# A change to a kernel

A Trainium2 kernel in Tile. Each change is traced through the code before it is run; then its result is given, and at the end why.

## The inputs

From the reference program:

~~~python
D_MODEL = 1024
BATCH = 1
SEQ = 256
DEPTH = 1
CHUNK = 64
N_META = 16
ATT_HEADS = 8
HEAD_DIM = 64
ATT_WIDTH = ATT_HEADS * HEAD_DIM
Q_BLOCK = 128
SSM_WIDTH = D_MODEL // 2
SSM_GROUP = 16
SSM_GROUPS = SSM_WIDTH // SSM_GROUP
SSM_STATE = 64
N_EXPERTS = 32
TOP_K = 4
D_EXPERT = D_MODEL
SWIGLU_LIMIT = 7.0
SWIGLU_ALPHA = 1.702
LN_EPS = 1e-5
DEEPNORM_ALPHA = (2.0 * DEPTH) ** 0.25
DEEPNORM_BETA = (8.0 * DEPTH) ** -0.25
Q_OFF = 0
K_OFF = Q_OFF + ATT_WIDTH
V_OFF = K_OFF + ATT_WIDTH
F_OFF = V_OFF + ATT_WIDTH
U_OFF = F_OFF + ATT_HEADS
GA_OFF = U_OFF + SSM_WIDTH
GB_OFF = GA_OFF + D_MODEL
IN_COLS = GB_OFF + D_MODEL
kernel_name = "hybrid_fox_s5_moe_deepnorm"
~~~

The reference program's inputs, by name, type and shape:

~~~text
x: float32 [1, 256, 1024]
meta: float32 [16, 1024]
ln_in_g: float32 [1024]
ln_in_b: float32 [1024]
w_in: float32 [1, 1024, 4104]
b_f: float32 [1, 8]
w_up_a: float32 [1, 512, 1024]
w_up_b: float32 [1, 512, 1024]
w_o: float32 [1, 1024, 1024]
ssm_a_re: float32 [1, 32, 64]
ssm_a_im: float32 [1, 32, 64]
ssm_log_dt: float32 [1, 32]
ssm_b_re: float32 [1, 32, 64, 16]
ssm_b_im: float32 [1, 32, 64, 16]
ssm_c_re: float32 [1, 32, 16, 64]
ssm_c_im: float32 [1, 32, 16, 64]
ssm_d: float32 [1, 32, 16]
w_glu: float32 [1, 512, 512]
b_glu: float32 [1, 512]
ln1_g: float32 [1, 1024]
ln1_b: float32 [1, 1024]
w_router: float32 [1, 1024, 32]
b_router: float32 [1, 32]
w_gate: float32 [1, 32, 1024, 1024]
b_gate: float32 [1, 32, 1024]
w_up: float32 [1, 32, 1024, 1024]
b_up: float32 [1, 32, 1024]
w_down: float32 [1, 32, 1024, 1024]
b_down: float32 [1, 32, 1024]
ln2_g: float32 [1, 1024]
ln2_b: float32 [1, 1024]
~~~

## The kernel

This version passes the check below. Parts that the changes do not touch are left out, as marked.

~~~python
import math
from contextlib import ExitStack
import concourse.bass as bass
import concourse.tile as tile
from concourse import mybir
from concourse.masks import make_identity
from concourse._compat import with_exitstack
F32 = mybir.dt.float32
F32R = mybir.dt.float32r
BF16 = mybir.dt.bfloat16
I32 = mybir.dt.int32
U32 = mybir.dt.uint32
AF = mybir.ActivationFunctionType
ALU = mybir.AluOpType
AX = mybir.AxisListType
PSUM = bass.MemoryType.PSUM
ENG = mybir.EngineType
P = 128
D = 1024
KD = D // P
SEQ = 256
NMETA = 16
T = SEQ + NMETA
NH = 8
DH = 64
NG = 32
NC_ = 16
NS = 64
NPAIR = NG // 2
NE = 32
NWA, NWB, NWC = 4, 7, 4
NLEV = 9
HP = 120
CH = T // 2
M0 = NMETA // 2
TOPK = 4
CAP = 64
EPS = 1e-5
ALPHA = 2.0 ** 0.25
MAGIC = 12582912.0
NEG = -3.0e38
V_OFF, F_OFF, U_OFF, GA_OFF, GB_OFF, IN_COLS = 1024, 1536, 1544, 2056, 3080, 4104
@with_exitstack
def hybrid_trunk_kernel(ctx: ExitStack, tc: tile.TileContext, x, meta, ln_in_g, ln_in_b, w_in, b_f,
# ... lines 45 to 48 left out
    V, S, G, TE = nc.vector, nc.scalar, nc.gpsimd, nc.tensor
    def dump(name, ap):
        if dbg and name in dbg:
            nc.gpsimd.dma_start(dbg[name], ap)
    def bc(ap, axis, n):
        a = ap.unsqueeze(axis)
        shape = list(a.shape)
        shape[axis] = n
        return a.broadcast_to(shape)
    x2 = x.rearrange("b t d -> (b t) d")
    out2 = out.rearrange("b t d -> (b t) d")
    const = ctx.enter_context(tc.tile_pool(name="const", bufs=1))
    keep = ctx.enter_context(tc.tile_pool(name="keep", bufs=1))
    wA = ctx.enter_context(tc.tile_pool(name="wA", bufs=NWA))
    front, scan, att = ExitStack(), ExitStack(), ExitStack()
    ps = front.enter_context(tc.tile_pool(name="ps", bufs=6, space=PSUM))
    fk = ctx.enter_context(tc.tile_pool(name="fk", bufs=1, side="right"))
    sp = scan.enter_context(tc.tile_pool(name="sp", bufs=1, side="right"))
    psb = scan.enter_context(tc.tile_pool(name="psb", bufs=1, space=PSUM))
    ap_ = att.enter_context(tc.tile_pool(name="ap", bufs=1, side="right"))
    order = ExitStack()
    order.enter_context(tc.manual_schedule(engines={ENG.PE, ENG.SP}))
    def pst(cols, dt=F32, rows=P):
        t = ps.tile([P, 512], F32, name="ps", tag="ps")
        return t[:rows, :cols]
    xall = ap_.tile([P, 2, D], F32, name="xall", tag="pr1")
    xt = [xall[:, i] for i in range(2)]
    mt = ap_.tile([P, D], F32, name="mt", tag="pr0")
    ident = const.tile([P, P], F32, name="ident")
# ... lines 78 to 80 left out
    prow0 = sp.tile([P, P], F32, name="prow0", tag="y", bufs=1)
    prow = sp.tile([P, P], F32, name="prow")
    prow2 = sp.tile([P, P], F32, name="prow2", tag="ya", bufs=1)
    ldt = sp.tile([16, 2], F32, name="ldt")
    def slab(src, kt, parts=2):
        n = src.shape[1] // 2
        src = src.rearrange("(k p) n -> p k n", p=P)
        vs = []
        for i in range(2):
            v_ = wA.tile([P, 2048], F32, name="w", tag="w")[:, :kt * n].rearrange("p (k n) -> p k n", n=n)
            nc.sync.dma_start(v_, src[:, :, i * n:(i + 1) * n])
            vs.append(v_)
        return vs
    def wslice(c0):
        return slab(w_in[0, :, c0:c0 + 512], KD)
    for n in range(2):
        nc.sync.dma_start(xt[0][:, n * 512:(n + 1) * 512], x2[0:P, n * 512:(n + 1) * 512])
# ... lines 98 to 109 left out
    wf = sp.tile([P, KD, NH], F32, name="wf")
# ... lines 111 to 115 left out
    bt = [ap_.tile([P, NPAIR, NC_], F32, name=f"bt{i}", tag="pT", bufs=4) for i in range(2)]
    for t_, a in zip(bt, (b_re, b_im)):
        nc.sync.dma_start(t_, a.rearrange("l (j g) p c -> (l g p) j c", g=2))
    ctt = ap_.tile([P, 2, 4, NS], F32, name="ctt", tag="vmz")
# ... lines 120 to 123 left out
    wr = sp.tile([P, KD, NE], F32, name="wr")
    brow = sp.tile([1, NE], F32, name="brow")
    nc.sync.dma_start(wr, w_router[0].rearrange("(k p) n -> p k n", p=P))
    nc.sync.dma_start(brow, b_router)
    identb = ap_.tile([P, P], BF16, name="identb")
    identr = const.tile([P, P], F32R, name="identr")
    cmask = ap_.tile([P, P], BF16, name="cmask")
    ones = const.tile([P, T], F32, name="ones")
    warm = const.tile([P, 1], F32, name="warm")
    S.activation(warm, ident[:, 0:1], AF.Identity)
    S.copy(identr, ident)
    wfp = ap_.tile([P, KD, P], F32, name="wfp", tag="vn")
    bz = sp.tile([P, 4, 2, 224], F32, name="bz")
    qA = keep.tile([P, NH, SEQ], F32, name="qA", tag="gate0")
    kA = keep.tile([P, NH, T], F32, name="kA", tag="gate1")
    wrg = keep.tile([P, KD, NE], F32, name="wrg")
    rsum = keep.tile([P, 2 * NE], F32, name="rsum")
    iot = const.tile([P, CAP], F32, name="iot")
    ioe = const.tile([P, NE], F32, name="ioe")
    tri = const.tile([P, P], BF16, name="tri")
    onesb = const.tile([P, P], BF16, name="onesb")
    def rsqrt_steps(y, hv):
        r = hv.shape[0]
        ti = const.tile([P, 1], I32, name="nti", tag="nti", bufs=3)[:r]
        t = const.tile([P, 1], F32, name="nt", tag="nt", bufs=3)[:r]
        yield V.tensor_single_scalar(ti, hv.bitcast(I32), 1, ALU.logical_shift_right)
        yield V.tensor_scalar(y.bitcast(I32), ti, -1.0, float(0x5F3759DF - (1 << 22) - (1 << 31)),
                              op0=ALU.mult, op1=ALU.add)
        for _ in range(3):
            yield V.scalar_tensor_tensor(t, y, hv, y, op0=ALU.mult, op1=ALU.mult)
            yield V.scalar_tensor_tensor(y, t, -1.5, y, op0=ALU.add, op1=ALU.mult)
    def norm_steps(halves_, res, eps=EPS):
        r = halves_[0].shape[0]
        rs, nm, mv = (t_[:r] for t_ in res)
        st = const.tile([P, 2, 6], F32, name="st", tag="st", bufs=3)[:r]
        va = const.tile([P, 1], F32, name="va", tag="va", bufs=3)[:r]
        for c, h_ in enumerate(halves_):
            yield V.bn_stats(st[:, c], h_)
        yield V.bn_aggr(mv, st)
        yield V.tensor_scalar(va, mv[:, 1:2], eps, 0.5, op0=ALU.add, op1=ALU.mult)
        yield from rsqrt_steps(rs, va)
        yield V.scalar_tensor_tensor(nm, mv[:, 0:1], -1.0, rs, op0=ALU.mult, op1=ALU.mult)
    def norm_tiles():
        return [const.tile([P, n], F32, name=t_, tag=t_, bufs=5) for t_, n in (("rs", 1), ("nm", 1), ("mv", 2))]
    def steps(n, *gens):
        gens = list(gens)
        while gens and n != 0:
            n -= 1
            gens = [g for g in gens if next(g, None) is not None]
    pcol0 = sp.tile([P, 16], F32, name="pcol0")
    pcol = keep.tile([P, NROW], F32, name="pcol")
    pcol2 = keep.tile([P, 16], F32, name="pcol2")
    hTh = fk.tile([P, KD, T], F32R, name="hTh", tag="hTh")
    hTl = fk.tile([P, KD, T], F32R, name="hTl", tag="hTl")
    def col(r, n=1):
        return pcol[:, r:r + n]
    def col2(r, n=1):
        return pcol2[:, r:r + n]
    def lo(eng, dst, full, hi):
        eng.tensor_sub(dst, full, hi.bitcast(F32))
    whs = fk.tile([P, 4, 512], F32R, name="whs", tag="whs")
    wls = fk.tile([P, 4, 512], F32R, name="wls", tag="wls")
    piece = [0]
    def halves(views, w=P, low=True, hi=()):
        out = []
        with tc.high_priority(offset=HP):
            for v_, eng in views:
# ... lines 191 to 194 left out
                if eng in hi:
                    V.tensor_copy(wh, v_)
                else:
                    S.copy(wh, v_)
                if low:
                    lo(eng, wl, v_, wh)
                out += [(wh[:, k], wl[:, k]) for k in range(nk)] if low else [(wh, wl)]
        return out
    def mm3(pt, lh, ll, rh, rl, first, last):
        TE.matmul(pt, lh, rh, start=first, stop=False)
        TE.matmul(pt, lh, rl, start=False, stop=False)
        TE.matmul(pt, ll, rh, start=False, stop=last)
    def project(w, j, n0, n1):
        v_ = w[j // 2][:, :, (j % 2) * P:(j % 2 + 1) * P]
        hl = halves([(v_[:, 0:4], V), (v_[:, 4:8], G)])
        pt = pst(n1 - n0)
        for k in range(KD):
            mm3(pt, *hl[k], hTh[:, k, n0:n1], hTl[:, k, n0:n1], k == 0, k == KD - 1)
        return pt
    uT = sp.tile([P, 4, T], F32, name="uT")
    def u_tile(j):
        return S.copy(uT[:, j], project(wu, j, 0, T))
    res = [norm_tiles() for _ in range(3)]
    gens = [norm_steps([t_[:, 0:512], t_[:, 512:]], r_) for t_, r_ in zip(xt, res)]
    sq = sp.tile([NMETA, D], F32, name="sq", tag="E", bufs=2)
    with tc.manual_schedule(engines={ENG.DVE, ENG.Activation, ENG.Pool}):
# ... lines 221 to 226 left out
        S.copy(pcol0, pp)
        rs_m, nm_m, sm = (t_[:NMETA] for t_ in res[2])
        va_m = const.tile([P, 1], F32, name="va", tag="va", bufs=3)[:NMETA]
        S.activation(sq, mt[:NMETA], AF.Identity, accum_out=sm[:, 0:1])
        steps(4, gens[0])
        V.tensor_scalar_mul(nm_m, sm[:, 0:1], -1.0 / D)
        S.activation(sq, mt[:NMETA], AF.Square, bias=nm_m, accum_out=sm[:, 1:2])
        steps(4, gens[1], gens[0])
        steps(4, gens[0], gens[1])
        V.tensor_scalar(va_m, sm[:, 1:2], 0.5 / D, 0.5 * EPS, op0=ALU.mult, op1=ALU.add)
        g = rsqrt_steps(rs_m, va_m)
        steps(-1, gens[0], gens[1], g)
        V.tensor_mul(nm_m, nm_m, rs_m)
        xn = S.activation(xt[0], xt[0], AF.Identity, scale=res[0][0], bias=res[0][1])
        pp = pst(NROW)
        TE.transpose(pp, prow[:NROW], ident[:NROW, :NROW])
        V.tensor_copy(pcol, pp)
        w0 = halves([(wu[0][:, 0:4, 0:P], V), (wu[0][:, 4:8, 0:P], G)], low=False)
        for n in range(2):
            ns = slice(n * 512, n * 512 + 512)
            V.tensor_scalar(xt[1][:, ns], xt[1][:, ns], res[1][0], res[1][1], op0=ALU.mult, op1=ALU.add)
            G.tensor_scalar(mt[:NMETA, ns], mt[:NMETA, ns], res[2][0][:NMETA], res[2][1][:NMETA],
                            op0=ALU.mult, op1=ALU.add)
        lo(V, w0[0][1], wu[0][:, 0:4, 0:P], w0[0][0])
        lo(G, w0[1][1], wu[0][:, 4:8, 0:P], w0[1][0])
        for k in range(KD):
            pt = pst(T)
            ks = slice(k * P, (k + 1) * P)
            for i in range(2):
                TE.transpose(pt[:, NMETA + i * P:NMETA + (i + 1) * P], xt[i][:, ks], ident)
            TE.transpose(pt[:, 0:NMETA], mt[:NMETA, ks], ident[:NMETA, :NMETA])
            hf_ = sp.tile([P, T], F32, name="hf_", tag="p2", bufs=3)
            eng = G if k in (1, 3, 5) else V
            S.activation(hf_, pt, AF.Identity, scale=pcol0[:, k:k + 1], bias=pcol0[:, 8 + k:9 + k])
            if eng is G:
                G.tensor_scalar(hTh[:, k], hf_, 1.0, 1.0, op0=ALU.mult, op1=ALU.mult)
            else:
                V.tensor_copy(hTh[:, k], hf_)
            lo(eng, hTl[:, k], hf_, hTh[:, k])
# ... lines 266 to 278 left out
        G.tensor_scalar(identb, ident, 1.0, 1.0, op0=ALU.mult, op1=ALU.mult)
        G.memset(cmask, 0.0)
        G.affine_select(out=cmask, in_=cmask, compare_op=ALU.is_ge, fill=NEG, base=0,
                        pattern=[[-1, P]], channel_multiplier=1)
        G.iota(iot, pattern=[[1, CAP]], base=1, channel_multiplier=0, allow_small_or_imprecise_dtypes=True)
        G.iota(ioe, pattern=[[1, NE]], base=0, channel_multiplier=0, allow_small_or_imprecise_dtypes=True)
        G.memset(tri, 1.0)
        G.affine_select(out=tri, in_=tri, compare_op=ALU.is_gt, fill=0.0, base=0,
                        pattern=[[1, P]], channel_multiplier=-1)
        G.memset(onesb, 1.0)
    def pt16(name):
        return sp.tile([P, NPAIR], F32, name=name)
    def texp(dst, src, tag):
        a, n, b = (pt16(f"{tag}{i}") for i in range(3))
        ni = sp.tile([P, NPAIR], I32, name=f"{tag}i")
# ... lines 294 to 314 left out
    pw2 = sp.tile([P, NLEV], F32, name="pw2")
    for i in range(NLEV):
        G.memset(pw2[:, i:i + 1], float(2 ** i))
    def reduce_2pi(dst, src, n):
        V.tensor_scalar(n, src, 1.0 / (2 * math.pi), MAGIC, op0=ALU.mult, op1=ALU.add)
        V.tensor_scalar_add(n, n, -MAGIC)
        V.scalar_tensor_tensor(dst, n, -C1, src, op0=ALU.mult, op1=ALU.add)
        V.scalar_tensor_tensor(dst, n, -C2, dst, op0=ALU.mult, op1=ALU.add)
        V.scalar_tensor_tensor(dst, n, -C3, dst, op0=ALU.mult, op1=ALU.add)
    reduce_2pi(hf, th, nn)
    NW = NLEV * NPAIR
    aw, nw, hw, h2, sn, cs = (sp.tile([P, NW], F32, name=n, tag=t_, bufs=b_) for n, t_, b_ in
# ... lines 327 to 335 left out
        V.scalar_tensor_tensor(sn, sn, c, h2, op0=ALU.add, op1=ALU.mult)
    V.scalar_tensor_tensor(sn, sn, 1.0, hw, op0=ALU.add, op1=ALU.mult)
    V.tensor_scalar_mul(cs, h2, -1.0 / f(14))
    for c in (1.0 / f(12), -1.0 / f(10), 1.0 / f(8), -1.0 / f(6), 1.0 / f(4), -1.0 / f(2)):
        V.scalar_tensor_tensor(cs, cs, c, h2, op0=ALU.add, op1=ALU.mult)
    V.tensor_scalar_add(cs, cs, 1.0)
    ew = sp.tile([P, 2, NW], F32, name="ew")
# ... lines 343 to 347 left out
    are, aim = col(R_ARE, 16), col(R_AIM, 16)
# ... lines 349 to 365 left out
    bb = sp.tile([P, 4, NPAIR, NC_], F32, name="bb")
    q1 = ap_.tile([P, NPAIR, NC_], F32, name="q1", tag="pT", bufs=4)
    q2 = ap_.tile([P, NPAIR, NC_], F32, name="q2", tag="pT", bufs=4)
# ... lines 369 to 375 left out
    msk = sp.tile([P, 2], F32, name="msk")
# ... lines 377 to 379 left out
    cT = [sp.tile([P, 512], F32, name=f"cT{i}") for i in range(2)]
    for i in range(2):
        cz = sp.tile([P, 4, 2, NS], F32, name="cz", tag="E", bufs=2)
        for g2 in range(2):
            V.tensor_scalar(cz[:, :, g2], ct[i], msk[:, g2:g2 + 1], 1.0 if i == 0 else -1.0,
                            op0=ALU.mult, op1=ALU.mult)
        pt = pst(512)
# ... lines 387 to 389 left out
    cL = [sp.tile([P, NPAIR, 32], F32, name=f"cL{i}") for i in range(2)]
    ct0, ct1 = (t_.rearrange("p (j c) -> p j c", c=32) for t_ in cT)
    for o, x0, x1, op in ((0, ct0, ct1, ALU.add), (1, ct1, ct0, ALU.subtract)):
        q3 = sp.tile([P, NPAIR, 32], F32, name="q3", tag="E", bufs=2)
# ... lines 394 to 397 left out
    E0 = sp.tile([P, 2, NPAIR, 16], F32, name="E0")
    def double(eng, E, n, m, lev, j0, nj):
        c0 = (lev + 1) * NPAIR + j0
        lc, ls = (bc(ew[:, i, c0:c0 + nj], 2, m).unsqueeze(1).broadcast_to([P, 2, nj, m]) for i in range(2))
        tmp = sp.tile([P, 512], F32, name="etmp", tag="etmp")[:, :2 * nj * m].rearrange("p (r j n) -> p r j n", r=2, j=nj)
        eng.tensor_mul(E[:, :, :, n:n + m], E[:, :, :, 0:m], lc)
        eng.tensor_mul(tmp, E[:, :, :, 0:m], ls)
        eng.tensor_sub(E[:, 0, :, n:n + m], E[:, 0, :, n:n + m], tmp[:, 1])
        eng.tensor_add(E[:, 1, :, n:n + m], E[:, 1, :, n:n + m], tmp[:, 0])
# ... lines 407 to 409 left out
    def tables(q):
        E = sp.tile([P, 2, 4, CH], F32, name="E", tag="E", bufs=2)
        j0 = 4 * q
        S.copy(E[:, :, :, 0:16], E0[:, :, j0:j0 + 4])
        n, lev = 16, 4
        while n < CH:
            m = min(n, CH - n)
            double(V, E, n, m, lev, j0, 4)
            n, lev = n + m, lev + 1
        Es[q] = E
    Ws, pys = {}, {}
    Ms = {}
    def scan_b(u):
        q, j0, h = u // 2, 2 * u, u % 2
        for g2 in range(2):
            r = slice(g2 * NS, (g2 + 1) * NS)
            G.tensor_scalar(bz[r, :, :, 96 + 16 * g2:112 + 16 * g2], bb[r, :, j0:j0 + 2], 1.0, 1.0,
                            op0=ALU.mult, op1=ALU.mult)
        bT = sp.tile([P, 4, 2, P], F32, name="bT", tag="bT", bufs=2)
        if h == 0:
            Ms[q] = pst(P)
        for o in range(0, 4, 2):
            pt = pst(512)
            for i in range(2):
                for jj in range(2):
                    c = (2 * i + jj) * P
                    c0 = 96 - 64 * h - 32 * jj
                    TE.transpose(pt[:, c:c + P], bz[:, o + i, jj, c0:c0 + P], ident)
            S.copy(bT[:, o:o + 2].rearrange("p a b n -> p (a b n)"), pt)
        for jj in range(2):
            c0, j = 96 - 64 * h - 32 * jj, j0 + jj
            for i in range(2):
                TE.matmul(Ms[q][:, 64 * h + 32 * jj:64 * h + 32 * jj + 32], bz[:, 2 + i, jj, c0:c0 + P],
                          cT[i][:, 32 * j:32 * j + 32], start=i == 0, stop=i == 1)
        if h == 1:
            M = sp.tile([P, P], F32, name="M", tag="M", bufs=2)
            S.copy(M, Ms[q])
            Ms[q] = M
        W = sp.tile([P, 2, 2, CH], F32, name="W", tag="p1", bufs=3)
        Ws[u] = W, bT
    def scan_u(u):
        q, h = u // 2, u % 2
        E, (W, bT) = Es[q], Ws[u]
        pb = psb.tile([P, 2, 512], F32, name="pb", tag="pb")
# ... lines 454 to 460 left out
        p2 = sp.tile([P, 2, 2, CH], F32, name="p2", tag="p2", bufs=3)
# ... lines 462 to 469 left out
        p2 = sp.tile([P, 2, 2, CH], F32, name="p2", tag="p2", bufs=3)
# ... lines 471 to 474 left out
    y2T = fk.tile([P, 4, SEQ], F32, name="y2T", tag="y2T", bufs=1)
    y2hl = keep.tile([P, 2, 4, SEQ], F32R, name="y2hl", tag="acc")
    y2h, y2l = y2hl[:, 0], y2hl[:, 1]
    def scan_out(u):
# ... lines 479 to 481 left out
        py = pys[q]
        W = Ws[u][0]
        for jj in range(2):
            j = 2 * u + jj
            r = 64 * h + 32 * jj
            for o, c_ in ((0, [t_[:, j] for t_ in cL]), (1, [t_[:, 32 * j:32 * j + 32] for t_ in cT])):
                for i in range(2):
                    TE.matmul(py[r:r + 32, o * P:(o + 1) * P], c_[i], W[:, jj, i, M0 - 1 + o:M0 - 1 + o + P],
                              start=o == 0 and i == 0, stop=o == 1 and i == 1, skip_group_check=True)
        if h == 1:
            TE.matmul(py[:, :P], Ms[q], uT[:, q, NMETA::2], start=False, stop=True, skip_group_check=True)
            y = sp.tile([P, T], F32, name="y", tag="y", bufs=1)[:, :SEQ]
            ya = sp.tile([P, T], F32, name="ya", tag="ya", bufs=1)[:, :SEQ]
# ... lines 495 to 500 left out
            V.tensor_mul(ya, ya, y)
            S.activation(ya, ya, AF.Tanh, scale=math.sqrt(2.0 / math.pi))
            V.scalar_tensor_tensor(y2T[:, q], ya, 1.0, y, op0=ALU.add, op1=ALU.mult)
            S.copy(y2h[:, q], y2T[:, q])
# ... lines 505 to 508 left out
    wsum = sp.tile([P, 2, NE], F32, name="wsum")
# ... lines 510 to 519 left out
    fx = sp.tile([P, T], F32, name="fx", tag="y", bufs=1)
    fa = sp.tile([P, T], F32, name="fa", tag="ya", bufs=1)
    Ft = ap_.tile([P, T], F32, name="Ft")
    V.tensor_scalar_add(fx, pt, col2(R_BF))
    V.scalar_tensor_tensor(fa, fx, -1.0, fx, op0=ALU.mult, op1=ALU.min)
    S.activation(fa, fa, AF.Exp)
    S.activation(fa, fa, AF.Ln, bias=1.0)
    V.scalar_tensor_tensor(fx, fx, 0.0, fa, op0=ALU.min, op1=ALU.subtract)
    V.tensor_tensor_scan(Ft, ones, fx, 0.0, ALU.mult, ALU.add)
    for par, (ba, b2) in enumerate(((64, 96), (0, 32))):
# ... lines 530 to 534 left out
    def k_tile(j):
        pt = project(wk, j, 0, T)
        S.copy(kA[0:64, 2 * j], pt[0:64])
        S.copy(kA[64:128, 2 * j + 1], pt[64:128])
    def q_tile(j):
        pt = project(wq, j, NMETA, T)
        S.mul(qA[0:64, 2 * j], pt[0:64], 0.125)
        S.mul(qA[64:128, 2 * j + 1], pt[64:128], 0.125)
    vT = ap_.tile([P, 4, T], F32, name="vT")
    def v_tile(j):
        S.copy(vT[:, j], project(wv, j, 0, T))
# ... lines 546 to 563 left out
    pr = [ap_.tile([P, NH, NMETA + (i + 1) * P], F32, name=f"pr{i}", tag=f"pr{i}") for i in range(2)]
    def scores(h):
        for i in range(2):
            n = NMETA + (i + 1) * P
            sc = pst(n)
            TE.matmul(sc, qA[:, h, i * P:(i + 1) * P], kA[:, h, :n], start=True, stop=False)
            TE.matmul(sc[:, n - P:], identb, cmask, start=False, stop=True)
            sm = ap_.tile([P, 3], F32, name="sm", tag="sm", bufs=4)
            V.reduce_max(sm[:, 0:1], sc, AX.X, negate=True)
            S.activation(pr[i][:, h], sc, AF.Exp, bias=sm[:, 0:1], accum_out=sm[:, 1:2])
            V.reciprocal(sm[:, 2:3], sm[:, 1:2])
            S.mul(pr[i][:, h], pr[i][:, h], sm[:, 2:3])
# ... lines 576 to 598 left out
    vmz = ap_.tile([P, 4, P], F32, name="vmz", tag="vmz")
# ... lines 600 to 604 left out
    vm = ap_.tile([P, 512], F32, name="vm")
    vn = ap_.tile([P, 2, 512], F32, name="vn", tag="vn")
# ... lines 607 to 614 left out
    pm = ap_.tile([P, SEQ], F32, name="pm")
    pt = pst(SEQ)
    for i in range(2):
        pmc = ap_.tile([P, NH, NMETA], F32, name="pmc", tag="pmc", bufs=2)
# ... lines 619 to 621 left out
    yahl = keep.tile([P, 2, 4, SEQ], F32R, name="yahl", tag="z1")
    yah, yal = yahl[:, 0], yahl[:, 1]
    def values(j):
        pa = pst(SEQ)
        pTs = []
        for g in range(2):
# ... lines 628 to 632 left out
            pT = ap_.tile([P, 384], F32, name="pT", tag="pT", bufs=4)
# ... lines 634 to 642 left out
            TE.matmul(pa[g * 64:g * 64 + 64, P:], vn[:, 1, h * 64:h * 64 + 64], pTs[g][:, 256:384],
                      start=False, stop=True, skip_group_check=True)
        S.mul(yah[:, j], pa, 0.5 / ALPHA)
        V.scalar_tensor_tensor(yal[:, j], pa, 0.5 / ALPHA, yah[:, j].bitcast(F32), op0=ALU.mult, op1=ALU.subtract)
    values(0)
    scan_out(4)
    values(1)
    values(2)
    scan_u(6)
    scan_b(7)
    values(3)
    att.close()
    moe = ExitStack()
    wC = moe.enter_context(tc.tile_pool(name="wC", bufs=NWC, reuse_waits="tile"))
    pools = {"wA": wA, "wC": wC, "fk": fk, "keep": keep}
    ready = {}
    nload = [0]
    slots = [("wC", "w")] * NWC + [("wB", "w")] * (NWB - 4) + [("wA", "w")] * NWA + [("keep", "gate1")]
    slots += [("wB", "w")] * 4 + [("fk", t_) for t_ in ("whs", "wls", "hTh", "hTl")]
    def part_load(t_, w, e, qtr, k):
        r = 256 * qtr + 128 * k
        nc.sync.dma_start(t_[:, k], w[0, e, r:r + 128])
    def expert_load(w, e, qtr, load=True):
        key = (w.tensor.name, e, qtr)
        if key in ready:
            return ready.pop(key)
        pool, tag = slots[nload[0] % len(slots)]
        nload[0] += 1
        t_ = pools[pool].tile([P, 2048], F32, name="w", tag=tag).rearrange("p (k n) -> p k n", n=D)
        if load:
            nc.sync.dma_start(t_, w[0, e, qtr * 256:qtr * 256 + 256].rearrange("(k p) n -> p k n", p=P))
        return t_
    def prefetch(n):
        seq = [(w, e, qtr) for e in range(2) for w in (w_gate, w_up) for qtr in range(4)]
        seq += [(w_down, e, qtr) for qtr in range(4) for e in range(2)]
        for _ in range(n):
            w, e, qtr = seq[nload[0]]
            ready[(w.tensor.name, e, qtr)] = expert_load(w, e, qtr)
    prefetch(2)
    gate = [keep.tile([P, KD, SEQ], F32, name=f"gate{i}", tag=f"gate{i}") for i in range(2)]
    def gate_tile(i, hf_, j):
        S.activation(gate[i][:, 4 * hf_ + j], project(wg[2 * i + hf_], j, NMETA, T), AF.Tanh, scale=0.5)
    gate_tile(0, 0, 0)
    scan_out(5)
    gate_tile(0, 0, 1)
    gate_tile(0, 0, 2)
# ... lines 689 to 696 left out
    wg.append(wslice(GB_OFF))
    prefetch(2)
    def up(w, yh, yl, d):
        n = w[0].shape[2] // P
        v_ = w[d // n][:, :, (d % n) * P:(d % n + 1) * P]
        hl = halves([(v_, G if d % 2 else V)])
        pt = pst(SEQ)
        for k in range(4):
            mm3(pt, *hl[k], yh[:, k], yl[:, k], k == 0, k == 3)
        return pt
    def up_a(d):
        pt = up(wua, yah, yal, d)
        V.scalar_tensor_tensor(gate[0][:, d], gate[0][:, d], 1.0, pt, op0=ALU.add, op1=ALU.mult)
# ... lines 710 to 716 left out
    bp = moe.enter_context(tc.tile_pool(name="bp", bufs=1, side="right"))
    mk = front.enter_context(tc.tile_pool(name="mk", bufs=2, side="right"))
    pw = front.enter_context(tc.tile_pool(name="pw", bufs=1, space=PSUM))
    wB = moe.enter_context(tc.tile_pool(name="wB", bufs=NWB, reuse_waits="tile"))
    pools["wB"] = wB
    wo = []
    for i in range(4):
        t_ = wB.tile([P, 2048], F32, name="w", tag="w").rearrange("p (k n) -> p k n", n=D)
# ... lines 725 to 735 left out
    for j in range(4):
        gate_tile(1, 1, j)
    prefetch(NWB - 4)
    wub = slab(w_up_b[0], 4)
    bh = mk.tile([P, 4], F32, name="bh")
    V.tensor_scalar_mul(bh, col2(R_BGLU, 4), 0.5)
    ybh, ybl = yah, yal
    for j in range(4):
        pt = up(wg_, y2h, y2l, j)
        tg = mk.tile([P, SEQ], F32, name="tg", tag="tg")
        S.activation(tg, pt, AF.Tanh, scale=0.25, bias=bh[:, j:j + 1])
        V.scalar_tensor_tensor(tg, tg, 1.0, y2T[:, j], op0=ALU.add, op1=ALU.mult)
        S.copy(ybh[:, j], tg)
        lo(V, ybl[:, j], tg, ybh[:, j])
    po = [pw.tile([P, 2, 512], F32, name="po", tag="po"), [pst(512), pst(512)]]
    po[0] = [po[0][:, n] for n in range(2)]
    for i in range(2):
        for k in range(KD):
            ts = slice(NMETA + i * P, NMETA + (i + 1) * P)
            pt = po[i][k // 4][:, (k % 4) * P:(k % 4 + 1) * P]
            for j, h_ in enumerate((hTh, hTl)):
                TE.matmul(pt, h_[:, k, ts], identr, start=j == 0 and k % 4 == 0, stop=False, skip_group_check=True)
    bias = bp.tile([3 * NE, D], F32, name="bias")
    for j, src in enumerate((b_gate, b_up, b_down)):
        nc.sync.dma_start(bias[NE * j:NE * j + NE], src[0])
    mTh = fk.tile([P, KD, SEQ], F32R, name="mTh", tag="hTh")
    mTl = fk.tile([P, KD, SEQ], F32R, name="mTl", tag="hTl")
    prefetch(NWA)
    for d in range(KD):
        pt = up(wub, ybh, ybl, d)
        m2 = mk.tile([P, SEQ], F32, name="m2", tag="m2")
# ... lines 767 to 770 left out
    z1 = keep.tile([P, 2, D], F32, name="z1", tag="z1")
    comb = keep.tile([P, 2, NE], F32, name="comb")
    maskb = keep.tile([P, 2, NE], BF16, name="maskb")
    posm = keep.tile([P, 2, NE], F32, name="posm")
    over = keep.tile([P, 2, NE], F32, name="over")
    norms = [None, None]
    def raw(i):
        with tc.high_priority(offset=HP):
            rs, nm, mv = res_ = norm_tiles()
            g = norm_steps(po[i], res_, EPS / ALPHA ** 2)
            for n in range(2):
                steps(1, g)
                S.copy(z1[:, i, n * 512:n * 512 + 512], po[i][n])
            steps(-1, g)
            nb = mk.tile([P, NE], F32, name="nb", tag="nb")
            V.scalar_tensor_tensor(nb, rsum[:, :NE], nm, rsum[:, NE:], op0=ALU.mult, op1=ALU.add)
        norms[i] = rs, nm, nb
    def normed(i):
        rs, nm, _ = norms[i]
        S.activation(z1[:, i, :512], z1[:, i, :512], AF.Identity, scale=rs, bias=nm)
        V.tensor_scalar(z1[:, i, 512:], z1[:, i, 512:], rs, nm, op0=ALU.mult, op1=ALU.add)
    z1T = [None, None]
    xy = keep.tile([P, 2, KD, P], F32, name="xy", tag="gate0")
    XT = xy[:, 0]
    Ysb = xy[:, 1].rearrange("p k n -> p (k n)")
    def affine(k, out_, in_):
        if k % 2:
            V.tensor_scalar(out_, in_, col(R_L1G + k), col(R_L1B + k), op0=ALU.mult, op1=ALU.add)
        else:
            S.activation(out_, in_, AF.Identity, scale=col(R_L1G + k), bias=col(R_L1B + k))
    def transposed(i):
        z1T[i] = xy[:, 1] if i else fk.tile([P, KD, P], F32, name="z1T", tag="y2T")
        for k4 in range(2):
            pt = pst(512)
            for k in range(4):
                TE.transpose(pt[:, k * P:(k + 1) * P], z1[:, i, (4 * k4 + k) * P:(4 * k4 + k + 1) * P], ident)
            S.copy(z1T[i][:, 4 * k4:4 * k4 + 4].rearrange("p k n -> p (k n)"), pt)
    def route(i):
        pl = pst(NE)
        for k in range(KD):
            TE.matmul(pl, z1T[i][:, k], wrg[:, k], start=k == 0, stop=k == KD - 1)
        rs, _, nb = norms[i]
        lg = mk.tile([P, NE], F32, name="lg", tag="lg")
        m8 = mk.tile([P, 8], F32, name="m8", tag="m8")
        x8 = mk.tile([P, 8], U32, name="x8", tag="x8")
        f8 = mk.tile([P, 8], F32, name="f8", tag="f8")
        oh = mk.tile([P, TOPK, NE], F32, name="oh", tag="oh")
        with tc.high_priority(offset=HP):
            V.scalar_tensor_tensor(lg, pl, rs, nb, op0=ALU.mult, op1=ALU.add)
            V.max(m8, lg)
            V.max_index(x8, m8, lg)
            V.tensor_copy(f8, x8)
            V.tensor_tensor(oh, bc(ioe, 1, TOPK), bc(f8[:, :TOPK], 2, NE), ALU.is_equal)
            with nc.allow_low_precision(reason="sums of zeros and ones"):
                V.tensor_reduce(maskb[:, i], oh.rearrange("p j e -> p e j"), AX.X, ALU.add)
        return m8, oh
    def positions(i):
        pq = pst(NE)
        TE.matmul(pq, tri, maskb[:, i], start=True, stop=i == 0)
        if i == 1:
            TE.matmul(pq, onesb, maskb[:, 0], start=False, stop=True)
        V.scalar_tensor_tensor(posm[:, i], pq, 1.0, maskb[:, i], op0=ALU.add, op1=ALU.mult)
    def weigh(i, m8, oh):
        wt = mk.tile([P, 8], F32, name="wt", tag="wt")
        V.tensor_scalar_mul(wt[:, 4:5], m8[:, 0:1], -1.0)
        S.activation(wt[:, 0:4], m8[:, 0:4], AF.Exp, bias=wt[:, 4:5], accum_out=wt[:, 5:6])
        V.reciprocal(wt[:, 6:7], wt[:, 5:6])
        V.tensor_scalar_mul(wt[:, 0:4], wt[:, 0:4], wt[:, 6:7])
        V.tensor_mul(oh, oh, bc(wt[:, 0:4], 2, NE))
        V.tensor_reduce(comb[:, i], oh.rearrange("p j e -> p e j"), AX.X, ALU.add)
        V.scalar_tensor_tensor(over[:, i], posm[:, i], float(CAP), comb[:, i], op0=ALU.is_gt, op1=ALU.mult)
    def mm3_acc(pt, lh, ll, rh, rl, last):
        TE.matmul(pt, lh, rh, start=False, stop=False, skip_group_check=True)
        TE.matmul(pt, lh, rl, start=False, stop=False, skip_group_check=True)
        TE.matmul(pt, ll, rh, start=False, stop=last, skip_group_check=True)
# ... lines 846 to 851 left out
    def gather_mm(pts, sel, i):
        for k in range(KD):
            TE.matmul(pts[k // 4][:, (k % 4) * P:(k % 4 + 1) * P], z1[:, i, k * P:(k + 1) * P],
                      sel[:, i].rearrange("p e s -> p (e s)"), start=i == 0 and k % 4 == 0, stop=i == 1,
                      skip_group_check=True)
    def select(sel, p, i0, i1):
        V.tensor_tensor(sel[:, i0:i1], iot.unsqueeze(1).unsqueeze(1).broadcast_to([P, i1 - i0, 2, CAP]),
                        bc(posm[:, i0:i1, 2 * p:2 * p + 2], 3, CAP), ALU.is_equal)
    sel0 = mk.tile([P, 2, 2, CAP], F32, name="sel0", tag="sel0", bufs=1)
    pts0 = pw.tile([P, 2, 512], F32, name="po", tag="po")
    pts0 = [pts0[:, n] for n in range(2)]
    for k in range(KD):
        v_ = wo[k // 2][:, k % 2].rearrange("p (a n) -> p a n", a=2)
        hl = halves([(v_[:, 0:1], V), (v_[:, 1:2], G)], w=512)
        for n in range(2):
            mm3_acc(po[1][n], mTh[:, k, P:], mTl[:, k, P:], *hl[n], k == KD - 1)
        if k == 1:
            transposed(0)
            normed(0)
        elif k == 3:
            r0 = route(0)
        elif k == 5:
            positions(0)
            select(sel0, 0, 0, 1)
        elif k == 6:
            gather_mm(pts0, sel0, 0)
    prefetch(1 + 4 + 4)
    raw(1)
    transposed(1)
    normed(1)
    r1 = route(1)
    positions(1)
    select(sel0, 0, 1, 2)
    gather_mm(pts0, sel0, 1)
    for k in range(KD):
        affine(k, XT[:, k], pts0[k // 4][:, (k % 4) * P:(k % 4 + 1) * P])
    weigh(0, *r0)
    weigh(1, *r1)
    pq = pst(NE)
    for i in range(2):
        TE.matmul(pq, onesb, maskb[:, i], start=i == 0, stop=i == 1)
    cnt = keep.tile([P, NE + 1], F32, name="cnt")
    cnti = keep.tile([P, NE + 1], I32, name="cnti")
    V.tensor_copy(cnt[:, 0:NE], pq)
    V.reduce_max(cnt[:, NE:NE + 1], cnt[:, 0:NE], AX.X)
    V.tensor_copy(cnti, cnt)
# ... lines 898 to 900 left out
    mp = moe.enter_context(tc.tile_pool(name="mp", bufs=1, side="right", reuse_waits="tile"))
    pg = moe.enter_context(tc.tile_pool(name="pg", bufs=2, space=PSUM, reuse_waits="tile"))
    py_ = moe.enter_context(tc.tile_pool(name="py", bufs=1, space=PSUM, reuse_waits="tile"))
    px = moe.enter_context(tc.tile_pool(name="px", bufs=2, space=PSUM, reuse_waits="tile"))
    ups = fk.tile([P, 2, 512], F32, name="ups", tag="y2T")
    acc = keep.tile([P, 2, D], F32, name="acc", tag="acc")
    def broadcast(r, n):
        pt = px.tile([P, 512], F32, name="px", tag="px")
        for k in range(4):
            TE.matmul(pt[:, k * P:(k + 1) * P], col(r + 4 * n + k).broadcast_to([P, P]), ident,
                      start=k == 0, stop=k == 3, skip_group_check=True)
        return pt
    def residual():
        for n in range(2):
            ns = slice(n * 512, n * 512 + 512)
            pg_, pb_ = broadcast(R_L1G, n), broadcast(R_L1B, n)
            for i in range(2):
                a = acc[:, i, ns]
                V.scalar_tensor_tensor(a, z1[:, i, ns], ALPHA, pg_, op0=ALU.mult, op1=ALU.mult)
                V.scalar_tensor_tensor(a, pb_, ALPHA, a, op0=ALU.mult, op1=ALU.add)
    def weights(p, sel):
        V.tensor_mul(sel, sel, bc(comb[:, :, 2 * p:2 * p + 2], 3, CAP))
        pt = px.tile([P, 512], F32, name="px", tag="px")
        for i in range(2):
            TE.transpose(pt[:, i * P:(i + 1) * P], sel[:, i].rearrange("p e s -> p (e s)"), ident)
        selT = mp.tile([P, SEQ], F32, name="selT", tag="selT", bufs=2)
        S.copy(selT, pt[:, :SEQ])
        return selT
    def gather(p):
        sel = mp.tile([P, 2, 2, CAP], F32, name="sel", tag="sel", bufs=1)
        select(sel, p, 0, 2)
        if p:
            pts = [px.tile([P, 512], F32, name="px", tag="px") for _ in range(2)]
            for i in range(2):
                gather_mm(pts, sel, i)
            for k in range(KD):
                affine(k, XT[:, k], pts[k // 4][:, (k % 4) * P:(k % 4 + 1) * P])
            return weights(p, sel)
        return sel
    def gate_up(e, between=None):
        c0 = CAP * (e % 2)
        pos_ = []
        for j, (w, tag) in enumerate(((w_gate, "pg"), (w_up, "pu"))):
            pt = pg.tile([P, 512], F32, name=tag, tag=tag)
            if between and j == 1:
                between()
            for qtr in range(4):
                wt = expert_load(w, e, qtr)
                for k in range(2):
                    kk = 2 * qtr + k
                    for n in range(2):
                        TE.matmul(pt[64 * n:64 * n + 64], XT[:, kk, c0:c0 + CAP], wt[:, k, n * 512:n * 512 + 512],
                                  start=kk == 0, stop=False, skip_group_check=True)
            bs = slice(NE * j, NE * j + NE)
            for n in range(2):
                TE.matmul(pt[64 * n:64 * n + 64], ident[bs, NE * j + e:NE * j + e + 1].broadcast_to([NE, CAP]),
                          bias[bs, n * 512:n * 512 + 512], start=False, stop=True, skip_group_check=True)
            pos_.append(pt)
        return pos_
    def activate(e, pgt, put):
        up = ups[:, e % 2]
        V.tensor_scalar_min(pgt, pgt, 7.0)
        S.activation(up, pgt, AF.Sigmoid, scale=1.702)
        V.tensor_mul(up, up, pgt)
        V.tensor_scalar(put, put, 7.0, -7.0, op0=ALU.min, op1=ALU.max)
        V.scalar_tensor_tensor(up, put, 1.0, up, op0=ALU.add, op1=ALU.mult)
        return up
    def act_T(up):
        pt = px.tile([P, 512], F32, name="px", tag="px")
        for j in range(4):
            TE.transpose(pt[:, j * P:(j + 1) * P], up[:, j * P:(j + 1) * P], ident)
        aT = mp.tile([P, 4, 2, CAP], F32, name="aT", tag="aT", bufs=2)
        S.copy(aT.rearrange("p j h s -> p (j h s)"), pt)
        return aT
    def down(p, aTs, between=None):
        Yp = [py_.tile([P, 512], F32, name="Yp", tag=f"Yp{n}") for n in range(2)]
        for qtr in range(4):
            if between and qtr in (1, 2):
                between(qtr - 1)
            wd = [expert_load(w_down, 2 * p + g, qtr) for g in range(2)]
            for k, n in ((0, 0), (0, 1), (1, 0), (1, 1)):
                half, j = qtr // 2, 2 * (qtr % 2) + k
                for g in range(2):
                    TE.matmul(Yp[n][64 * g:64 * g + 64], aTs[g][:, j, half],
                              wd[g][:, k, n * 512:n * 512 + 512],
                              start=qtr == 0 and k == 0, stop=qtr == 3 and k == 1, skip_group_check=True)
        V.tensor_copy(Ysb[:, :512], Yp[0])
        S.copy(Ysb[:, 512:], Yp[1])
    def combine(p, selT):
        for i in range(2):
            for n in range(2):
                pt = px.tile([P, 512], F32, name="px", tag="px")
                ns = slice(n * 512, n * 512 + 512)
                TE.matmul(pt, selT[:, i * P:(i + 1) * P], Ysb[:, ns], start=True, stop=True)
                V.tensor_add(acc[:, i, ns], acc[:, i, ns], pt)
    def down_bias(i):
        pt = px.tile([P, 512], F32, name="px", tag="px")
        bs = slice(2 * NE, 3 * NE)
        TE.matmul(pt[bs, 0:P], comb[:, i], ident, start=True, stop=True)
        cbT = mp.tile([P, SEQ], F32, name="cbT", tag="sel", bufs=1)[:, :P]
        V.tensor_copy(cbT[bs], pt[bs, 0:P])
        for n in range(2):
            pt = px.tile([P, 512], F32, name="px", tag="px")
            ns = slice(n * 512, n * 512 + 512)
            TE.matmul(pt, cbT[bs], bias[bs, ns], start=True, stop=True)
            V.tensor_add(acc[:, i, ns], acc[:, i, ns], pt)
    gb2 = []
    def norm_rows():
        gb2.append(keep.tile([P, 2, D], F32, name="gb2", tag="gate1"))
        for j, r in enumerate((R_L2G, R_L2B)):
            for n in range(2):
                S.copy(gb2[0][:, j, n * 512:n * 512 + 512], broadcast(r, n))
    selT = gather(0)
    prev = None
    for p in range(NE // 2):
# ... lines 1016 to 1020 left out
        if p:
            combine(p - 1, prev)
        upB = activate(1, *gate_up(2 * p + 1, norm_rows if p + 1 == NE // 2 else None))
        aA = act_T(upA)
        if p == 0:
            selT = weights(0, selT)
        nxt = gather(p + 1) if p + 1 < NE // 2 else None
        aB = act_T(upB)
        if p + 1 < NE // 2:
            down(p, (aA, aB))
        prev = selT
        selT = nxt
    for qtr in range(3):
        for g in range(2):
            e = NE - 2 + g
            ready[w_down.tensor.name, e, qtr] = expert_load(w_down, e, qtr)
    lasts = [expert_load(w_down, NE - 2 + g, 3, load=False) for g in range(2)]
    for k in range(2):
# ... lines 1039 to 1043 left out
    with tc.If(anyc > CAP):
        def slot(pool):
            return pool.tile([P, 2048], F32, name="w", tag="w")
        h1Td = slot(wB).rearrange("p (k t) -> p k t", k=KD)
        for k in range(KD):
            pt = px.tile([P, 512], F32, name="px", tag="px")
            for i in range(2):
                TE.transpose(pt[:, i * P:(i + 1) * P], z1[:, i, k * P:(k + 1) * P], ident)
            affine(k, h1Td[:, k], pt[:, :SEQ])
        with tc.For_i(0, NE, 1) as e:
            ce = nc.values_load(cnti[0:1, bass.ds(e, 1)], min_val=0, max_val=SEQ)
            with tc.If(ce > CAP):
                def weights_of(w, pool):
                    ts = []
                    for qtr in range(4):
                        ts.append(slot(pool).rearrange("p (k n) -> p k n", n=D))
                        nc.sync.dma_start(ts[-1], w[0, bass.ds(e, 1), qtr * 256:qtr * 256 + 256]
                                          .rearrange("o (k p) n -> p (o k) n", p=P))
                    return ts
                scr = slot(wB)
                a, sg, br, bu = scr[:, 0:512], scr[:, 512:1024], scr[0:1, 1024:], scr[32:33, 1024:]
                nc.sync.dma_start(br, b_gate[0, bass.ds(e, 1), :])
                nc.sync.dma_start(bu, b_up[0, bass.ds(e, 1), :])
                aT = slot(wB).rearrange("p (k t) -> p k t", k=KD)
                wg_e, wu_e = weights_of(w_gate, wB), weights_of(w_up, wA)
                for i in range(2):
                    for n in range(2):
                        ns = slice(n * 512, n * 512 + 512)
                        pts = []
                        for ws, bb_, r, tag in ((wg_e, br, 0, "pg"), (wu_e, bu, 32, "pu")):
                            pt = pg.tile([P, 512], F32, name=tag, tag=tag)
                            TE.matmul(pt, ones[r:r + 1, 0:P], bb_[:, ns], start=True, stop=False)
                            for k in range(KD):
                                TE.matmul(pt, h1Td[:, k, i * P:(i + 1) * P], ws[k // 2][:, k % 2, ns],
                                          start=False, stop=k == KD - 1)
                            pts.append(pt)
                        V.tensor_scalar_min(a, pts[0], 7.0)
                        S.activation(sg, a, AF.Sigmoid, scale=1.702)
                        V.tensor_mul(sg, sg, a)
                        V.tensor_scalar(a, pts[1], 7.0, -7.0, op0=ALU.min, op1=ALU.max)
                        V.scalar_tensor_tensor(a, a, 1.0, sg, op0=ALU.add, op1=ALU.mult)
                        pt = px.tile([P, 512], F32, name="px", tag="px")
# ... lines 1086 to 1090 left out
                for i in range(2):
                    for n in range(2):
                        ns = slice(n * 512, n * 512 + 512)
                        pt = px.tile([P, 512], F32, name="px", tag="px")
                        for k in range(KD):
                            TE.matmul(pt, aT[:, k, i * P:(i + 1) * P], wd_e[k // 2][:, k % 2, ns],
                                      start=k == 0, stop=k == KD - 1)
                        V.scalar_tensor_tensor(acc[:, i, ns], pt, over[:, i, bass.ds(e, 1)], acc[:, i, ns],
                                               op0=ALU.mult, op1=ALU.add)
    with tc.manual_schedule(engines={ENG.PE, ENG.SP, ENG.DVE, ENG.Activation, ENG.Pool}):
        fin = [[pg.tile([P, 512], F32, name=t_, tag=t_) for t_ in ("pg", "pu")] for _ in range(2)]
        def sums(i):
            for n in range(2):
                TE.matmul(fin[i][n], ident, acc[:, i, n * 512:n * 512 + 512], start=True, stop=False)
        down(NE // 2 - 1, (aA, aB), sums)
        gm, bt_ = gb2[0][:, 0], gb2[0][:, 1]
        res = [norm_tiles() for _ in range(2)]
        gens = [norm_steps(fin[i], res[i]) for i in range(2)]
        def store(i, ns):
            (nc.scalar if i else nc.sync).dma_start(out2[i * P:(i + 1) * P, ns], acc[:, i, ns])
        def scaled(i, n):
            ns = slice(n * 512, n * 512 + 512)
            rs, _, mv = res[i]
            yield V.scalar_tensor_tensor(acc[:, i, ns], fin[i][n], mv[:, 0:1], gm[:, ns], op0=ALU.subtract, op1=ALU.mult)
            yield V.scalar_tensor_tensor(acc[:, i, ns], acc[:, i, ns], rs, bt_[:, ns], op0=ALU.mult, op1=ALU.add)
            store(i, ns)
        for i in range(2):
            for n in range(2):
                TE.matmul(fin[i][n], prev[:, i * P:(i + 1) * P], Ysb[:, n * 512:n * 512 + 512], start=False, stop=True)
        steps(6, gens[0])
        steps(1, gens[1])
        steps(2, gens[0])
        steps(4, *gens)
        steps(-1, *gens)
        ns = slice(512, 1024)
        S.activation(acc[:, 0, ns], fin[0][1], AF.Identity, scale=res[0][0], bias=res[0][1])
        G.tensor_mul(acc[:, 0, ns], acc[:, 0, ns], gm[:, ns])
        G.tensor_add(acc[:, 0, ns], acc[:, 0, ns], bt_[:, ns])
        store(0, ns)
        steps(-1, scaled(0, 0))
        steps(-1, scaled(1, 0))
        steps(-1, scaled(1, 1))
    moe.close()
_INS = ["x", "meta", "ln_in_g", "ln_in_b", "w_in", "b_f", "w_up_a", "w_up_b", "w_o", "ssm_a_re", "ssm_a_im",
        "ssm_log_dt", "ssm_b_re", "ssm_b_im", "ssm_c_re", "ssm_c_im", "ssm_d", "w_glu", "b_glu", "ln1_g", "ln1_b",
        "w_router", "b_router", "w_gate", "b_gate", "w_up", "b_up", "w_down", "b_down", "ln2_g", "ln2_b"]
_OUTS = [((1, 256, 1024), "float32")]
def kernel(**inputs):
    import numpy as _np
    import concourse.bacc as _bacc
    import concourse.tile as _tile
    from concourse import mybir as _mybir
    from concourse.bass_utils import run_bass_kernel_spmd as _run
    nc = _bacc.Bacc("TRN2", target_bir_lowering=False, num_devices=1)
    arrays, args = {}, []
    for name in _INS:
        a = _np.ascontiguousarray(inputs[name])
        arrays[f"in_{name}_dram"] = a
        args.append(nc.dram_tensor(f"in_{name}_dram", a.shape, _mybir.dt.from_np(a.dtype), kind="ExternalInput").ap())
    for i, (shape, dtype) in enumerate(_OUTS):
        dt = _mybir.dt.from_np(_np.dtype(dtype))
        args.append(nc.dram_tensor(f"out_{i}_dram", shape, dt, kind="ExternalOutput").ap())
# ... lines 1153 to 1157 left out
~~~

## The check

Each version is built for the chip and then run in the instruction-level simulator with its race detector on. The run must end, and the outputs must be finite and agree with the reference within bounds. A version can fail by a data race, a semaphore race, a deadlock, NaN or inf, wrong values, a read of memory that it has not written, or a refusal by the build. The simulator fills memory that was never written with NaN and refuses most reads of bytes that still belong to an earlier tile. Tile gives a tile its slot at its first write; tiles of one tag take their slots in the order in which the code first writes them, while other ready work may be reordered; a deadlock over slots is found when the kernel is built.

## Change 1, to the kernel above

~~~diff
--- before.py
+++ after.py
@@ -659,6 +659,7 @@
     nload = [0]
     slots = [("wC", "w")] * NWC + [("wB", "w")] * (NWB - 4) + [("wA", "w")] * NWA + [("keep", "gate1")]
     slots += [("wB", "w")] * 4 + [("fk", t_) for t_ in ("whs", "wls", "hTh", "hTl")]
+    first = slots[:NWC + NWB + NWA - 3] + [("keep", "acc")] + slots[NWC + NWB + NWA - 3:]
     def part_load(t_, w, e, qtr, k):
         r = 256 * qtr + 128 * k
         nc.sync.dma_start(t_[:, k], w[0, e, r:r + 128])
@@ -666,7 +667,8 @@
         key = (w.tensor.name, e, qtr)
         if key in ready:
             return ready.pop(key)
-        pool, tag = slots[nload[0] % len(slots)]
+        n = nload[0]
+        pool, tag = first[n] if n < len(first) else slots[(n - len(first)) % len(slots)]
         nload[0] += 1
         t_ = pools[pool].tile([P, 2048], F32, name="w", tag=tag).rearrange("p (k n) -> p k n", n=D)
         if load:
@@ -875,7 +877,7 @@
             select(sel0, 0, 0, 1)
         elif k == 6:
             gather_mm(pts0, sel0, 0)
-    prefetch(1 + 4 + 4)
+    prefetch(2 + 4 + 4)
     raw(1)
     transposed(1)
     normed(1)
@@ -1108,12 +1110,20 @@
         gens = [norm_steps(fin[i], res[i]) for i in range(2)]
         def store(i, ns):
             (nc.scalar if i else nc.sync).dma_start(out2[i * P:(i + 1) * P, ns], acc[:, i, ns])
-        def scaled(i, n):
-            ns = slice(n * 512, n * 512 + 512)
-            rs, _, mv = res[i]
-            yield V.scalar_tensor_tensor(acc[:, i, ns], fin[i][n], mv[:, 0:1], gm[:, ns], op0=ALU.subtract, op1=ALU.mult)
-            yield V.scalar_tensor_tensor(acc[:, i, ns], acc[:, i, ns], rs, bt_[:, ns], op0=ALU.mult, op1=ALU.add)
+        def centred(i, c0, c1):
+            ns = slice(c0, c1)
+            V.scalar_tensor_tensor(acc[:, i, ns], fin[i][c0 // 512][:, c0 % 512:c0 % 512 + c1 - c0], res[i][2][:, 0:1],
+                                   gm[:, ns], op0=ALU.subtract, op1=ALU.mult)
+        def shifted(i, c0, c1):
+            ns = slice(c0, c1)
+            V.scalar_tensor_tensor(acc[:, i, ns], acc[:, i, ns], res[i][0], bt_[:, ns], op0=ALU.mult, op1=ALU.add)
             store(i, ns)
+        def on_pool(i, c0, c1):
+            ns = slice(c0, c1)
+            S.activation(acc[:, i, ns], fin[i][c0 // 512][:, c0 % 512:c0 % 512 + c1 - c0], AF.Identity,
+                         scale=res[i][0], bias=res[i][1])
+            G.tensor_mul(acc[:, i, ns], acc[:, i, ns], gm[:, ns])
+            G.tensor_add(acc[:, i, ns], acc[:, i, ns], bt_[:, ns])
         for i in range(2):
             for n in range(2):
                 TE.matmul(fin[i][n], prev[:, i * P:(i + 1) * P], Ysb[:, n * 512:n * 512 + 512], start=False, stop=True)
@@ -1122,14 +1132,16 @@
         steps(2, gens[0])
         steps(4, *gens)
         steps(-1, *gens)
-        ns = slice(512, 1024)
-        S.activation(acc[:, 0, ns], fin[0][1], AF.Identity, scale=res[0][0], bias=res[0][1])
-        G.tensor_mul(acc[:, 0, ns], acc[:, 0, ns], gm[:, ns])
-        G.tensor_add(acc[:, 0, ns], acc[:, 0, ns], bt_[:, ns])
-        store(0, ns)
-        steps(-1, scaled(0, 0))
-        steps(-1, scaled(1, 0))
-        steps(-1, scaled(1, 1))
+        on_pool(0, 512, 1024)
+        on_pool(1, 768, 1024)
+        centred(0, 0, 512)
+        centred(1, 0, 512)
+        shifted(0, 0, 512)
+        store(0, slice(512, 1024))
+        centred(1, 512, 768)
+        shifted(1, 0, 512)
+        shifted(1, 512, 768)
+        store(1, slice(768, 1024))
     moe.close()
 _INS = ["x", "meta", "ln_in_g", "ln_in_b", "w_in", "b_f", "w_up_a", "w_up_b", "w_o", "ssm_a_re", "ssm_a_im",
         "ssm_log_dt", "ssm_b_re", "ssm_b_im", "ssm_c_re", "ssm_c_im", "ssm_d", "w_glu", "b_glu", "ln1_g", "ln1_b",
~~~

### Trace

**Step 1. The diff, hunk by hunk.**
- Hunk 1 adds `first`, a copy of `slots` with `("keep", "acc")` inserted at index `NWC + NWB + NWA - 3`.
- Hunk 2 makes `expert_load` use `first[n]` for the opening loads and `slots[(n - len(first)) % len(slots)]` afterwards.
- Hunk 3 changes `prefetch(1 + 4 + 4)` to `prefetch(2 + 4 + 4)`.
- Hunk 4 replaces the generator `scaled` by `centred`, `shifted` and `on_pool`. They touch `acc`, the PSUM tiles `fin`, `gm`, `bt_` and `res`.
- Hunk 5 reorders the tail. Row block 1 is split at column 768, and its last 256 columns go through Activation and Pool.

**Step 2. The lists in numbers.** `slots` holds 4 wC (0-3), 3 wB (4-6), 4 wA (7-10), gate1 (11), 4 wB (12-15), then whs, wls, hTh, hTl (16-19), 20 entries in all. The insertion index is 4+7+4-3 = 12. So `first` has gate1 at 11, acc at 12, wB at 13-16 and fk at 17-20, 21 entries in all. Load 21 takes `slots[0]`.

**Step 3. Prefetch counts.** The visible calls are 2, 2, `NWB - 4` = 3 and `NWA` = 4, giving 11 (lines 689-696 are left out, but 11 is exactly where the old batch of 1+4+4 met gate1). The new batch of 10 covers loads 11 to 20. `seq` has 16 + 8 = 24 entries, so index 20 exists: `w_down`, expert 0, quarter 2. It is stored under the key that `down(0, ...)` asks for, and load 21 is then quarter 2 of expert 1. The data under each key is right.

**Step 4. Size and life of the acc slot.** `y2hl` is 2·4·256·4 = 8192 bytes per partition, the weight tile 2048·4 = 8192, and `acc` 2·1024·4 = 8192. No space is added. The last printed readers of `y2h` and `y2l` are the `up(wg_, y2h, y2l, j)` products, on PE well before the batch of ten, so the DMA of load 12 can get the slot.

**Step 5. Is load 12 finished before `acc` is first written?** Load 12 is `w_up`, expert 1, quarter 0, read by `gate_up(1)` in trip p = 0. `acc` is first written in `residual()`, whose call is not printed (it may be in lines 1016-1020). It must come before `combine(0, prev)` in trip p = 1. If it came ahead of `gate_up(1)`, its px tiles could wait on matmuls queued behind them; if in trip 1, it is harmless. The printed lines do not decide this, so nothing rests on it.

**Step 6. Does the rotation still suit the other tag users?** The other special tag is gate1: `norm_rows` takes `gb2 = keep.tile([P, 2, D], F32, name="gb2", tag="gate1")`, in a pool with `bufs=1`. Which loads fall on gate1, before and after?
- Old: n = 11 + 20k, so 11, 31, ..., 351, 371, 391.
- New: n = 11, then 21 + 11 + 20k, so 32, 52, ..., 352, 372, 392.

**Step 7. Numbering the loads of the last pair.** Each pair makes 16 gate/up loads and 8 down loads, 24 in all. Prefetching does not alter the numbers, because `seq` follows the same order and a ready key returns without counting. Trip 0 covers 0-23, a middle trip p = 7 covers 168-191, and trip 15 begins at 360. There gate of expert 30 is 360-363, up is 364-367, gate of expert 31 is 368-371, and up of expert 31 is 372-375. The down loads are 376-383: six whole loads and two `load=False` tiles. The total is 32·12 = 384.

**Step 8. Where `gb2` sits in that order.** `gate_up(2 * p + 1, norm_rows if p + 1 == NE // 2 else None)` passes `norm_rows` for expert 31. Inside, `if between and j == 1: between()` stands before `for qtr in range(4): wt = expert_load(...)`. So `gb2` gets its first write (`S.copy(gb2[0][:, j, ...], broadcast(r, n))`) after load 371 and before load 372.

Under the old numbering 371 was the last gate1 load, and 391 is past the end. The fit was exact. Under the new numbering load 372, quarter 0 of `w_up` for expert 31, is a gate1 tile whose first write follows `gb2`'s.

**Step 9. Can load 372 ever get its slot?** With one buffer the weight tile needs `gb2` released. `gb2` is read at the tail, through `gm, bt_ = gb2[0][:, 0], gb2[0][:, 1]`, in `centred`, `shifted` and `on_pool`. Those need `fin`, which receives `acc` and `TE.matmul(fin[i][n], prev..., Ysb...)`. `Ysb` comes from `down(NE // 2 - 1, (aA, aB), sums)`, and `aB` comes from `activate(1, *gate_up(31, ...))`, whose up product reads load 372. The chain is closed: load 372 → release of `gb2` → tail reads → final `down` → `aB` → up matmuls of expert 31 → load 372.

**Step 10. Could reordering open the cycle?** Tiles of one tag are first written in code order, so the weight DMA cannot take the slot ahead of the `gb2` copies. Moving the tail reads earlier is barred by true data dependences. An extra expert load in the unseen lines, 1016-1020 among them, could shift the count. It would also have shifted the old alignment: one extra load before `norm_rows` would have put old load 371 behind `gb2`, in a version that passes. Nothing closes the suspicion.

**Step 11. The rewritten tail.** Column coverage is complete: block 0 has 0-512 and 512-1024; block 1 has 0-512, 512-768 and 768-1024. `fin[1][1][:, 256:512]` gives 256 columns for `on_pool(1, 768, 1024)`, and `fin[1][1][:, 0:256]` serves `centred(1, 512, 768)`. `res[i][1]` is minus mean times rs, the right bias for Activation. Pool reads only `acc` and `gb2`, both SBUF, which respects the rule that GpSimd cannot reach PSUM.

**Step 12. Shared bank in the tail.** Activation and Vector both read the bank of `fin[1][1]`. The Trainium skill's PSUM page names read against read in one bank and quadrant as a collision. Tile orders two engines on one bank of a tensor, and Activation's read is issued first in code, so Vector waits. Each `store` follows its last writer in code, and the data dependence gives the wait. Nothing wrong is found here.

**Step 13. Weighing.** The acc loan in Step 5 is a possible fault. The gate1 cycle of Steps 7 to 10 follows from printed counts and holds on every schedule. The extra list entry shifts the rotation by one, so the weight tile of load 372 queues behind `gb2`, which is held to the end. The forecast is a slot deadlock, found when the kernel is built.

Verdict before the run: it deadlocks (chance of passing: 4 in 100).

### Result

The version deadlocked.

~~~text
DeadlockException: Deadlock detected!
Tile w_6791 (needed by I-6792, InstDMACopy from kernel.py::675) is waiting for a slot of tag 'gate1' of pool 'keep' (bufs=1); all of that tag's slots are held by gb2_6766.
If the tiles on a line above must be live at the same time, raise bufs= for their tag or give some of them another tag.
  line 1165, in kernel: with _tile.TileContext(nc, schedule_with_timeline_sim=True) as tc:
~~~

## Trying a fix

Steps 6 to 10 found this: w_6791, written by I-6792, the copy at line 675, is load 372, and gb2_6766 holds the single gate1 slot. The repair must end the shift at `(n - len(first))`; that also keeps load 376 off wB.

~~~diff
--- before.py
+++ after.py
@@ -669,5 +669,5 @@
             return ready.pop(key)
         n = nload[0]
-        pool, tag = first[n] if n < len(first) else slots[(n - len(first)) % len(slots)]
+        pool, tag = first[n] if n < len(first) else slots[n % len(slots)]
         nload[0] += 1
         t_ = pools[pool].tile([P, 2048], F32, name="w", tag=tag).rearrange("p (k n) -> p k n", n=D)
~~~

From load 21 on, every load takes the tag it had in the passing kernel: gate1 ends at 371, and 376 to 383 fall on fk and wC, leaving all seven wB slots to the overflow branch. Loads 12 to 20 keep the change's order; load 20 uses hTl, so one wC turn is skipped. The acc loan remains a risk, but the build named only gate1 and had got as far as gb2. The rewritten tail has yet to run. Chance of passing: 90 in 100.

The patched version passed the check.

The run confirms that the patched version builds and passes with the `acc` loan, the batch of ten and the new tail; it was not run on a chip. The patch cures the fault for the check and gives up one `wC` turn, at load 20. "The repair must end the shift" is too strong: writing `gb2` after load 372 would also break that cycle. No run tested load 376 in `wB` alone.

## Why change 1 failed

The check states the rule: tiles of one tag are first written in code order, so with one buffer a later tile waits until the earlier one is released. That deadlocks when the earlier tile's last reader needs the later tile's data. Before the change the last `gate1` load came just ahead of `norm_rows`, and the next number of that tag lay past load 383.

On a chip. The build stops while the instructions are being ordered, so no program exists and nothing reaches a chip.

The trace in hindsight. The forecast was right, and by the real cause. Steps 6 to 9 decided it; their numbers recount correctly. Step 10 is false: "one extra load before `norm_rows` would have put old load 371 behind `gb2`". An extra load makes number 371 gate quarter 2 of expert 31, still ahead of `gb2`; one fewer load would put it behind. The old kernel's `gate1` alignment therefore did not exclude an extra load, which would have spared the new one. Step 13's "follows from printed counts" is too strong for the same reason: the count also rests on the left-out lines 1016-1020. The message settles that doubt, since a weight tile does wait behind `gb2`. Step 5's loan of `acc` is not blamed, and the patched version keeps it. The trace missed load 376 in `wB`, held across the overflow branch, where `h1Td`, `scr`, `aT` and four `wg_e` tiles need all seven slots. That is a likely second cycle, which no run showed; the patched version puts the load back on `whs`.

To carry over. When an entry is added to a slot rotation, taken out or moved, renumber the loads up to the last one, and check every tag that other tiles share, above all one with a single buffer, and every slot held across a later block against the other tiles that take those slots.
